# A change to a kernel

A Trainium2 kernel in Tile. Each change is traced through the code before it is run; then its result is given, and at the end why.

## The inputs

From the reference program:

~~~python
D_MODEL = 1024
BATCH = 1
SEQ = 512
DEPTH = 2
CHUNK = 64
N_META = 16
N_HEADS_A = 8
HEAD_DIM = 64
D_A = N_HEADS_A * HEAD_DIM
N_IDX_HEADS = 8
IDX_DIM = HEAD_DIM
TOPK_MAX = 256
POOL_WINDOWS = (2, 4, 8, 16)
N_POOL_GROUPS = len(POOL_WINDOWS)
D_B = D_MODEL // 2
POOL_GROUP_DIM = D_B // N_POOL_GROUPS
Q_BLOCK = 128
ROPE_THETA = 10000.0
EPS = 1e-6
NEG_INF = -1e30
IN_WIDTHS = (D_A, HEAD_DIM, HEAD_DIM, D_A, D_B, D_B, N_IDX_HEADS * IDX_DIM, IDX_DIM, N_IDX_HEADS, 2 * D_MODEL)
D_IN = sum(IN_WIDTHS)
kernel_name = 'hybrid_dsa_pool_gated_block'
_drawn_inputs = setup_inputs
def setup_inputs(seed: int = 0) -> dict:
    key = jax.random.key(seed)
    ks = jax.random.split(key, 12)
    def nrm(k, shape, scale):
        return scale * jax.random.normal(k, shape, jnp.float32)
    return {
        'x': nrm(ks[0], (BATCH, SEQ, D_MODEL), 1.0),
        'meta_tokens': nrm(ks[1], (N_META, D_MODEL), 1.0),
        'norm_gain': 1.0 + nrm(ks[2], (DEPTH, D_MODEL), 0.05),
        'w_in': nrm(ks[3], (DEPTH, D_MODEL, D_IN), D_MODEL ** -0.5),
        'q_norm_gain': 1.0 + nrm(ks[4], (DEPTH, HEAD_DIM), 0.05),
        'k_norm_gain': 1.0 + nrm(ks[5], (DEPTH, HEAD_DIM), 0.05),
        'pool_w': nrm(ks[6], (DEPTH, N_POOL_GROUPS, POOL_GROUP_DIM, POOL_GROUP_DIM), POOL_GROUP_DIM ** -0.5),
        'pool_b': nrm(ks[7], (DEPTH, D_B), 0.02),
        'pool_scale': 1.0 + nrm(ks[8], (DEPTH, D_B), 0.1),
        'w_branch_a': nrm(ks[9], (DEPTH, D_A, D_MODEL), D_A ** -0.5),
        'w_branch_b': nrm(ks[10], (DEPTH, D_B, D_MODEL), D_B ** -0.5),
        'w_out': nrm(ks[11], (DEPTH, D_MODEL, D_MODEL), D_MODEL ** -0.5),
    }
def setup_inputs(seed=0):
    import zlib
    import numpy as np
    out = dict(_drawn_inputs(seed))
    spreads = {}
    factors = {'q_norm_gain': 8.0, 'k_norm_gain': 8.0, 'pool_b': 6.016}
    for name, (base, spread) in spreads.items():
        noise = np.random.default_rng([zlib.crc32(name.encode()), seed]).standard_normal(out[name].shape)
        drawn = base * np.exp(spread * noise) if base else spread * noise
        out[name] = jnp.asarray(drawn.astype(out[name].dtype))
    for name, factor in factors.items():
        out[name] = (out[name] * factor).astype(out[name].dtype)
    return out
~~~

## The kernel

This version passes the check below. Parts that the changes do not touch are left out, as marked.

~~~python
from collections import deque
from contextlib import ExitStack, nullcontext
import concourse.bass as bass
import concourse.tile as tile
from concourse import mybir
from concourse._compat import with_exitstack
F32 = mybir.dt.float32
F32R = mybir.dt.float32r
AF = mybir.ActivationFunctionType
OP = mybir.AluOpType
AX = mybir.AxisListType
D = 1024
KT = D // 128
T = 528
# ... lines 15 to 23 left out
NCOL = 968
LB = 6
PB = 4
# ... lines 27 to 43 left out
class Metered:
    def __init__(self, engine, cost):
        self.engine, self.cost, self.us = engine, cost, 0.0
    def __getattr__(self, name):
        fn = getattr(self.engine, name)
        def call(*a, **k):
            self.us += self.cost(name, *a)
            return fn(*a, **k)
# ... lines 52 to 70 left out
def tile_block(ctx: ExitStack, tc: tile.TileContext, x, meta, w_in, pool_w, w_a, w_b, w_out, rows, hgain, c_tab, out):
    nc = tc.nc
    act, gp = nc.scalar, nc.gpsimd
    pe, dve = Metered(nc.tensor, pe_cost), Metered(nc.vector, dve_cost)
    one = ctx.enter_context(tc.tile_pool(name="one", bufs=1))
    wpool = ctx.enter_context(tc.tile_pool(name="wpool", bufs=2))
    tmp = ctx.enter_context(tc.tile_pool(name="tmp", bufs=2))
    psum = ctx.enter_context(tc.tile_pool(name="psum", bufs=4, space=bass.MemoryType.PSUM))
    ctx.enter_context(tc.manual_schedule(engines={mybir.EngineType.PE, mybir.EngineType.DVE}))
    def f(ap):
        return ap.bitcast(F32)
    BANKS = {"d": 3, "a": 4, "v": 1}
    def bank(tag, dt=F32):
        return psum.tile([128, 512], dt, tag=tag, name=tag, bufs=BANKS[tag])
    def w_rows(w, c0, cols):
        return w.rearrange("(k p) e -> p k e", p=128)[:, :, c0:c0 + cols]
    chunks = []
# ... lines 88 to 99 stand in the diff
        mixed |= set(range(len(chunks), len(chunks) + 8))
        chunks += [[(wi[:, :, c:c + 256], 0)] for c in (*mb, 2760, 3016, 3272, 3528)]
        chunks += [[(w_rows(w_a[l], c, 512), 0)] for c in (0, 512)]
        chunks += [[(w_rows(w_out[l], c, 256), 0)] for c in (0, 256, 512, 768)]
    W = {"load": 0, "prep": 0, "use": 0}
    raws, ready = {}, {}
    def w_place():
        c = W["load"]
        W["load"] += 1
        kt = chunks[c][0][0].shape[1]
        raws[c] = [wpool.tile([128, kt // 2, 2048 // kt], F32, tag="raw", name="raw", bufs=4) for s in range(2)]
        return c
    def w_fetch(c, s):
        kt = chunks[c][0][0].shape[1]
        for src, o in chunks[c]:
            nc.sync.dma_start(raws[c][s][:, :, o:o + src.shape[2]], src[:, s * kt // 2:(s + 1) * kt // 2, :])
    def w_load():
        if W["load"] < len(chunks):
# ... lines 118 to 127 left out
    def w_tile():
        return wpool.tile([128, 1024], F32R, tag="w", name="w", bufs=8)
    def w_prep_enqueue(casts_first=False, after=None):
        c = W["prep"]
        if c >= len(chunks):
            return
        W["prep"] += 1
        kt = chunks[c][0][0].shape[1]
# ... lines 136 to 142 left out
        parts = ready[c] = ([], [])
        def split(which):
            t = w_tile()
            if c in turned:
                parts[which].extend(t.rearrange("p (a k e) -> p k a e", a=2, k=4)[:, k] for k in range(4))
                return t.rearrange("p (a h d) -> p a h d", a=2, d=32)
            t = t.rearrange("p (k e) -> p k e", e=cols)
            parts[which].extend(t[:, k] for k in range(kt // 2))
            return t
        def raw_of(s):
            return raws[c][s].rearrange("p k (h a d) -> p a (k h) d", a=2, d=32) if c in turned else raws[c][s]
        his = {}
        def high(s):
            his[s] = split(0)
            act.copy(his[s], raw_of(s))
# ... lines 158 to 162 left out
        def second():
            low(0)
            high(1)
        def minus(s):
            t = split(1)
            act.activation(t, raws[c][s], AF.Copy, scale=-1.0)
            gp.dma_start(t, raws[c][s], accum_op=OP.add)
        def plus(s):
            t = split(0)
            act.copy(t, raws[c][s])
# ... lines 173 to 175 left out
        def highs():
            with tc.issue_after(after) if after else nullcontext():
# ... lines 178 to 183 left out
        else:
            prep_q.extend((lambda: high(0), second, lambda: low(1)))
    def mixed_prep(c):
# ... lines 187 to 190 left out
        def hi(n):
            t = w_tile().rearrange("p (s k e) -> p s k e", s=2, k=4)
            ops[n] = t
            act.copy(t[:, 0], blk[src[n]])
# ... lines 195 to 200 left out
        def i1():
            lo("a11")
            mix(dve, "a11", "a11", "a21", OP.subtract)
            hi("a12")
        def i2():
            lo("a12")
            blk["s2"] = tmp.tile([128, 544], F32, tag="L", name="s2", bufs=LB)[:, :512].rearrange(
                "p (k e) -> p k e", k=4)
            mix(dve, "s2", "a22", "a11", OP.subtract)
            mix(dve, "a21", "a21", "a22", OP.add)
        def i3():
            hi("s2")
        def i4():
            lo("s2")
            mix(dve, "a12", "a12", "s2", OP.subtract)
# ... lines 216 to 229 left out
        def counted(fn):
            def item():
                fn()
# ... lines 233 to 235 left out
        return [counted(fn) for fn in (i0, i1, i2, i3, i4, i5, i6, i7, i8)]
# ... lines 237 to 250 left out
    def later(fn, n=2):
        pend.append((count[0] + n, fn))
# ... lines 253 to 282 left out
        while spare[0] > 0 and sel:
            before = dve.us
            try:
                next(sel[0])
            except StopIteration:
                sel.popleft()
            spare[0] -= dve.us - before
        seen[1] = dve.us
    def flush():
        while pend:
            pend.popleft()[1]()
    def drain():
        while fill:
            pump()
    consts = one.tile([128, NCOL], F32, name="consts")
# ... lines 298 to 304 stand in the diff
    ones = one.tile([128, 1], F32, name="ones")
    dve.memset(ones, 1.0)
    act.activation(warm, ones, AF.Exp)
    idle = tmp.tile([128, 544], F32R, tag="L", name="idle", bufs=LB)
    gp.memset(f(idle), 0.0)
    gp.tensor_copy(idle[:, :512], f(idle[:, :512]))
    def spin(n):
        ps = bank("d")
        for _ in range(n):
            pe.matmul(ps[:, :512], idle[:, :128], idle[:, :512], start=True, stop=True)
# ... lines 315 to 324 stand in the diff
    dma(gains, bass.AP(tensor=hgain.tensor, offset=hgain.offset + 128, ap=[[0, 128], [64, 2], [1, 64]]))
    for h in range(4):
        dma(gq[32 * h:32 * h + 32].rearrange("p l a -> p (l a)"),
            bass.AP(tensor=hgain.tensor, offset=hgain.offset, ap=[[1, 32], [32, 4]]))
    w_fetch(kv, 1)
    for s in range(2):
        w_fetch(first, s)
    for t in range(2, 4):
        dma(xt[:, t, :], x[0, t * 128:(t + 1) * 128, :])
    ident = consts[:, 0:128]
    rect = consts[:, 128:192].rearrange("p (g c) -> p g c", g=4)
    repl = consts[:16, 192:320]
    hmask = consts[:, 320:328]
    ctab = consts[:, 328:648].rearrange("p (t d) -> p t d", t=5)
    stab = consts[:, 648:968].rearrange("p (t d) -> p t d", t=5)
    identr = one.tile([128, 128], F32R, name="identr")
    act.copy(identr, ident)
# ... lines 342 to 345 left out
    RES = [one.tile([128, KT, T], F32, tag="R", name="res")]
    dram = ctx.enter_context(tc.tile_pool(name="dram", bufs=1, space=bass.MemoryType.DRAM))
    KK = one.tile([128, 2, T], F32R, name="KK")
    KI = {}
    V = one.tile([128, 4, 64], F32, name="V")
    VM = one.tile([16, 64], F32, name="VM")
    wab = one.tile([128, 4, NH], F32, name="wab")
    wsg = one.tile([128, 4, NH], F32, name="wsg")
    CS = one.tile([128, 2, T], F32, name="CS")
    heads4 = one.tile([128, 4], F32, name="heads4")
    alt = one.tile([128, 1], F32, name="alt")
    BV = one.tile([128, 4, 2, 64], F32, name="BV")
    RQ = one.tile([128, 4, NH], F32, name="RQ")
    qm = one.tile([128, NH, 16], F32R, name="qm")
    rqm = one.tile([128, 1], F32, name="rqm")
    NR = one.tile([128, 4, NH], F32, name="NR")
    def small(n, name):
        return tmp.tile([128, n], F32, tag=f"sm{n}", name=name, bufs=6)
    def sheet(n, name):
        if n > HB:
# ... lines 366 to 372 stand in the diff
            gp.memset(alt[32 * h:32 * h + 32], 2.0 * (h % 2) - 1.0)
        for c, tab in enumerate((ctab, stab)):
            for ts_ in ((0, 1, 2), (3, 4)):
                tp = bank("a")
                a = TOK[ts_[0]][0]
                for t in ts_:
                    s, m = TOK[t]
                    for o in (0, 64):
                        pe.matmul(tp[o:o + 64, s - a:s - a + m], tab[:m, t], ident[:m, :m], start=True, stop=True)
                e = s + m
                act.activation(CS[:, c, a:e], tp[:, :e - a], AF.Copy, scale=alt if c else 1.0)
    def inv_rms(o, i, eng=gp):
        half = mhalf[:o.shape[0], :1].to_broadcast(list(o.shape))
        if i is not None:
            eng.tensor_scalar(o, i, EPS, None, op0=OP.add)
        gp.tensor_tensor(o, o, half, op=OP.pow)
    hhi = one.tile([128, KT, T], F32R, name="hhi")
    hlo = one.tile([128, KT, T], F32R, name="hlo")
    H = hhi, hlo
    NF = [None]
    def norm_half(l, hf, rstd, lag=1, pool=(1, 3, 5, 7)):
        a, n = (0, HB) if hf == 0 else (HB, T - HB)
# ... lines 395 to 398 left out
        if hf == 0:
            NF[0] = [one.tile([128, 4, T], F32, tag=tag, name="nf") for tag in ("Ahi", "Alo")]
        nf = [NF[0][k // 4][:, k % 4, a:a + n] for k in range(KT)]
        for k in range(KT + lag):
            if k < KT:
# ... lines 404 to 406 left out
                end = act.copy(hhi[:, k, a:a + n], t)
            if k >= lag:
                j = k - lag
                (gp if j in pool else dve).tensor_sub(hlo[:, j, a:a + n], nf[j], f(hhi[:, j, a:a + n]))
        return end.ins
    def plain_mm(ps, t, k, raw):
        s, m = TOK[t]
        pe.matmul(ps[:m, :KV], NF[0][k // 4][:, k % 4, s:s + m], raw[k // 4][:, k % 4, :KV], start=k == 0,
                  stop=k == KT - 1)
    def plain_trio(raw, mid):
        pss = [bank("v"), bank("d"), bank("d")]
        for k in range(KT):
# ... lines 419 to 421 left out
        for k in range(KT):
            plain_mm(pss[0], 0, k, raw)
        return pss
    def plain_group(t, raw):
        ps = bank("d")
        for k in range(KT):
# ... lines 428 to 431 left out
    def dense(w, mt_, a, n, rhs=H, kt=KT, late=False, turn=False):
        ps = bank("d")
        def part(wk):
            if turn:
                return wk[:, mt_]
            return wk[:, mt_ * 128:(mt_ + 1) * 128]
        steps = [(w[0], r, k) for k in range(kt) for r in rhs] + [(w[1], rhs[0], k) for k in range(kt)]
        if late:
            steps.sort(key=lambda e: e[1] is rhs[1])
        parts = max(n * kt // 1024, 1)
        for e, (ww, r, k) in enumerate(steps):
            pe.matmul(ps[:, :n], part(ww[k]), r[:, k, a:a + n], start=e == 0, stop=e == len(steps) - 1)
            if (e + 1) % (len(steps) // parts) == 0 and e + 1 < len(steps):
                (group_done if (e + 1) * 4 // len(steps) == 2 and parts == 4 else half_done)()
        return ps
    def kv_post(l, t, ps):
        s, m = TOK[t]
        p2 = ps[:m, :256].rearrange("p (g c) -> p g c", g=2)[:, :, 0:64]
        sq = tmp.tile([128, 64], F32, tag="tt", name="sq", bufs=TB)
# ... lines 451 to 454 left out
        t1 = tmp.tile([128, HB], F32, tag="tt", name="t1", bufs=TB)
        t2 = tmp.tile([128, HB], F32, tag="tt", name="t2", bufs=TB)
        v1 = t1[:m, :128].rearrange("p (g d) -> p g d", g=2)
        kg = t2[:m, 128:256].rearrange("p (g d) -> p g d", g=2)
        act.copy(kg[:, 1], p2[:, 1])
        dve.tensor_tensor(kg[:, 0], p2[:, 0], gains[:m, l], op=OP.mult)
        dve.tensor_tensor(t2[:m, :128].rearrange("p (g a d) -> p g a d", g=2, a=2),
                          kg.rearrange("p g (a d) -> p g a d", a=2)[:, :, ::-1, :],
                          stab[:m, t].rearrange("p (a d) -> p a d", a=2)[:, None].to_broadcast([m, 2, 2, 32]), op=OP.mult)
        dve.tensor_tensor(v1, kg, ctab[:m, t, None, :].to_broadcast([m, 2, 64]), op=OP.mult)
        if t:
            act.activation(V[:, t - 1, :], ps[:, 64:128], AF.Copy, scale=0.5)
            act.activation(wab[:, t - 1], ps[:, 192:200], AF.Abs, scale=IDX_SCALE)
            act.activation(wsg[:, t - 1], ps[:, 192:200], AF.Sign, scale=-1.0 if t == 1 else 1.0)
        else:
            act.activation(VM, ps[:m, 64:128], AF.Copy, scale=0.5)
            def meta_values():
                rp = bank("a")
                pe.matmul(rp[:, :64], repl, VM, start=True, stop=True)
                for h in range(NH):
# ... lines 475 to 481 stand in the diff
            dve.tensor_scalar(t1[:m, :64], t1[:m, :64], rk[:m], None, op0=OP.mult)
            act.copy(k4[:, :, 0], b1)
        def third():
            dve.tensor_sub(k4[:, :, 1], b1, f(k4[:, :, 0]))
        def trans():
            tp = bank("a", F32R)
            for j in range(4):
                pe.transpose(tp[:, j * 128:j * 128 + m], ks[:m, j, :], identr[:m, :m])
            t4 = f(tp).rearrange("p (g j c) -> p g j c", g=2, j=2)
            act.copy(KK[:, :, s:s + m], t4[:, 0, :, :m])
            act.copy(KI[0][:, :, s:s + m], t4[:, 1, :, :m])
# ... lines 493 to 506 stand in the diff
                sq[b] = tmp.tile([128, HB], F32, tag="tt", name="sq", bufs=TB)[:, :n]
                act.activation(sq[b], ps[:, :n], AF.Square, scale=HD ** -0.5)
# ... lines 509 to 533 stand in the diff
            sp = bank("a")
            for x_ in range(2):
                o = TOK[1 + 2 * hf + x_][0] - a
                pe.matmul(sp[:, 4 * x_:4 * x_ + 4], sq[0][:, o:o + 128], heads4, start=True, stop=True)
            r = RQ[:, 2 * hf:2 * hf + 2, 4 * g:4 * g + 4]
            dve.tensor_scalar(r, sp[:, :8].rearrange("p (t h) -> p t h", t=2), EPS, None, op0=OP.add)
            gp.tensor_tensor(r, r, mhalf[:, :, None].to_broadcast([128, 2, 4]), op=OP.pow)
            if a == 0:
                qm2 = tmp.tile([128, 4, 16], F32, tag="qm2", name="qm2", bufs=1)
                dve.tensor_tensor(qm2, heads4[:, :, None].to_broadcast([128, 4, 16]),
                                  sq[0][:, None, 0:16].to_broadcast([128, 4, 16]), op=OP.mult)
                def meta_norms():
                    sp = bank("a")
                    o = slice(64 * g, 64 * g + 64)
                    pe.matmul(sp[o, 0:1], qm2.rearrange("p h c -> p (h c)"), ones, start=True, stop=True)
# ... lines 549 to 567 stand in the diff
            group_done()
    SC = {}
    def index_steps(i, g, qS):
        n = NK[i]
        for hh in range(4):
            h = 4 * g + hh
            r = tmp.tile([128, 544], F32, tag="L", name="r", bufs=LB)
            for o, w in KPARTS[i]:
                ps = bank("a")
                pe.matmul(ps[:, :w], qS[:, hh, :], KI[0][:, 0, o:o + w], start=True, stop=False)
                pe.matmul(ps[:, :w], qS[:, hh, :], KI[0][:, 1, o:o + w], start=False, stop=True)
                e = min(w, n - o)
                act.activation(r[:, n - 1::-1] if i == 0 else r[:, o:o + e], ps[:, :e], AF.Relu,
                               scale=wab[:, i, h:h + 1])
            later(lambda h=h, r=r: accumulate(i, h, r), 1)
            yield
    def accumulate(i, h, r):
        n = NK[i]
        if h == 0:
            SC[i] = tmp.tile([128, n], F32, tag=f"sc{i}", name=f"sc{i}", bufs=1)
            dve.tensor_scalar(SC[i], r[:, :n], wsg[:, i, 0:1], 0.0, op0=OP.mult, op1=OP.add)
        else:
            dve.scalar_tensor_tensor(SC[i], r[:, :n], wsg[:, i, h:h + 1], SC[i], op0=OP.mult, op1=OP.add)
        if h == NH - 1:
# ... lines 592 to 595 left out
            if i % 2:
                sel.append(topk_steps([i - 1, i]))
# ... lines 598 to 616 left out
    def attention(ensure):
        st, pvs, pms, turned = {}, {}, {}, []
        def logits(u):
            i, j = divmod(u, 4)
            if j == 0:
                ensure(i)
                pms[i] = tmp.tile([128, NH, 16], F32, tag="pm", name="pm")
                dve.tensor_scalar(NR[:, i], RQ[:, i], -1.0, None, op0=OP.mult)
            st[u] = []
            for hh in range(2):
                h = 2 * j + hh
                qS = QS[i, h // 4][:, h % 4, :]
                for pi, (o, w) in enumerate(KPARTS[i]):
# ... lines 630 to 632 left out
                    st[u].append((hh, pi, o, w, ps))
        def soft(u):
# ... lines 635 to 637 left out
            L = {}
            for hh, pi, o, w, ps in st[u]:
                if pi == 0:
                    L[hh] = tmp.tile([128, 544], F32, tag="L", name="lt", bufs=LB)
                e = min(w, n - o)
                dve.tensor_tensor_reduce(L[hh][:, o:o + e], ps[:, :e], SC[i][:, n - 1::-1] if i == 0 else SC[i][:, o:o + e], 1.0,
                                         3e38 if pi == 0 else mn[:, hh:hh + 1], op0=OP.add, op1=OP.min,
                                         accum_out=mn[:, hh:hh + 1])
            dve.tensor_tensor(mn, mn, RQ[:, i, 2 * j:2 * j + 2], op=OP.mult)
            for hh in range(2):
                h = 2 * j + hh
                act.activation(L[hh][:, :n], L[hh][:, :n], AF.Exp, scale=NR[:, i, h:h + 1], bias=mn[:, hh:hh + 1],
                               accum_out=sm[:, hh:hh + 1])
            st[u] = L, sm
        def scale(u):
            i, j = divmod(u, 4)
            n = NK[i]
            L, sm = st[u]
            rs = small(2, "rs")
            dve.reciprocal(rs, sm)
            for hh in range(2):
                act.activation(L[hh][:, 16:n], L[hh][:, 16:n], AF.Copy, scale=rs[:, hh:hh + 1])
                (gp if j < 3 else dve).tensor_scalar(pms[i][:, 2 * j + hh, :], L[hh][:, 0:16], rs[:, hh:hh + 1], None, op0=OP.mult)
            st[u] = L
        def turn(u):
            i = u // 4
            L = st[u]
            pts = []
            for b0 in range(1, i + 2, 2):
                bs = [b for b in (b0, b0 + 1) if b <= i + 1]
                tp = bank("a")
                for x_, b in enumerate(bs):
                    for p in range(2):
                        c = (2 * x_ + p) * 128
                        pe.transpose(tp[:, c:c + 128], L[p][:, TOK[b][0]:TOK[b][0] + 128], ident)
                pt = ptile("pt")[:, :512].rearrange("p (a c) -> p a c", a=4)
                act.copy(pt[:, :2 * len(bs)], tp[:, :256 * len(bs)].rearrange("p (a c) -> p a c", c=128))
                pts.append((bs, pt))
            st[u] = pts
        def values(u):
# ... lines 678 to 680 left out
            for bs, pt in st.pop(u):
                for x_, b in enumerate(bs):
# ... lines 683 to 685 left out
        def meta_turn(i):
            tp = bank("a")
            pe.transpose(tp[:, :128], pms[i].rearrange("p h c -> p (h c)"), ident)
            pt = tmp.tile([128, 128], F32, tag="ptm", name="ptm", bufs=1)
            act.copy(pt, tp[:, :128])
# ... lines 691 to 695 left out
        def gated(i):
# ... lines 697 to 699 left out
            split_q.append((s, 128))
        for u in range(-1, 17):
# ... lines 702 to 708 left out
            if u >= 1:
                turned.append(u - 1)
                if u % 4 == 0 or (u > 8 and u % 2 == 0):
                    while turned:
                        values(turned.pop(0))
# ... lines 714 to 723 left out
    def meta_attn():
        ps = bank("a")
# ... lines 726 to 731 left out
        lt = tmp.tile([128, 544], F32, tag="L", name="lt", bufs=LB)
# ... lines 733 to 743 left out
        pt = ptile("pt")[:, :128].rearrange("p (a b c) -> p a b c", a=4, b=2)
        act.copy(pt[:16], tp[:16, :128].rearrange("p (a b c) -> p a b c", a=4, b=2))
# ... lines 746 to 752 left out
        split_q.append((0, 16))
        yield
    def sums_of_h(l, s0, n2):
        ts_ = one.tile([128, 2, 2, 4, T // 2], F32R, tag="R", name="hsum")
# ... lines 757 to 760 left out
        def sums(g):
            k = slice(2 * g, 2 * g + 2)
            a0, a1, b0, b1 = nf[0][:, k, c0], nf[0][:, k, c1], nf[1][:, k, c0], nf[1][:, k, c1]
            dve.tensor_tensor(a0, a1, a0, op=OP.subtract)
            dve.tensor_tensor(a1, b1, a1, op=OP.subtract)
            dve.tensor_tensor(b1, b1, a0, op=OP.subtract)
            dma(far[:, 0, g], a0)
            act.copy(ts_[:, 1, 0, k, :n2], a1)
            act.copy(ts_[:, 0, 0, k, :n2], b1)
        def lows(g):
            k = slice(2 * g, 2 * g + 2)
            a1, b0, b1 = nf[0][:, k, c1], nf[1][:, k, c0], nf[1][:, k, c1]
            dve.tensor_tensor(b0, b0, b1, op=OP.subtract)
            dma(far[:, 1, g], b0)
# ... lines 775 to 777 left out
        def fetch(w, g):
            if (w, g) == (0, 1):
                back[w, g] = [(slice(k, k + 1), sheet(n2, "hsheet")[:, None, :n2]) for k in (2, 3)]
            else:
                t = tmp.tile([128, T], F32, tag="B", name="hsheet", bufs=8) if w == 0 else sheet(T, "hsheet")
                back[w, g] = [(slice(2 * g, 2 * g + 2), t[:, :2 * n2].rearrange("p (k c) -> p k c", k=2))]
            for k, t in back[w, g]:
                dma(t, far[:, w, g, k.start - 2 * g:k.stop - 2 * g])
        def high(w, g):
            if w == 0 and not t1_:
                t1_.append(one.tile([128, 2, 4, T // 2], F32R, tag="Alo", name="hsum1"))
            for k, t in back[w, g]:
                act.copy(H[0][:, k, c1] if w else t1_[0][:, 0, k, :n2], t)
# ... lines 791 to 795 left out
        late = deque([lambda: fetch(1, 0), lambda: fetch(1, 1), lambda: high(1, 0), lambda: low(1, 0),
# ... lines 797 to 811 left out
        return early, late, last_sum, operands
    ROLES = [(0, 1, 2), (2, 0, 1), (1, 2, 0)]
    NEEDS = {"a11": 1, "a12": 2, "s2": 4, "s1": 5, "s3": 6, "s4": 7, "a22": 8}
    def mix_gates(zb, ta, s0, n2, operands, splits, alos):
        base = popped[0] - progress[W["use"]]
        for q in range(8):
# ... lines 818 to 824 left out
            def product(ps, name, start):
# ... lines 826 to 828 left out
                for k in range(4):
                    for e, (x, y) in enumerate(((0, 0), (0, 1), (1, 0))):
# ... lines 831 to 837 left out
            def gate(eh, t, src, in_sheet):
                j = 2 * q + eh
                cs = slice(s0 + t * n2, s0 + (t + 1) * n2)
                if q < 4:
                    th = src if in_sheet else sheet(n2, "th")[:, :n2]
                    act.activation(th, src, AF.Tanh, scale=0.5)
                    d = zb[:, j, cs]
                    later(lambda: dve.scalar_tensor_tensor(d, th, 1.0, d, op0=OP.add, op1=OP.mult), 2)
                else:
                    act.activation(ta[j - KT][:, cs], src, AF.Tanh, scale=0.5)
            def total(eh, t, ps, part):
                o = sheet(n2, "c")[:, :n2]
                dve.tensor_tensor(o, ps[:, :n2], part, op=OP.add)
                gate(eh, t, o, True)
            def out(ps, name):
                o = sheet(n2, name)[:, :n2]
                act.copy(o, ps[:, :n2])
                return o
            if q >= 4:
                for j in (2 * q - KT, 2 * q + 1 - KT):
                    ta[j] = tmp.tile([128, T], F32, tag="B", name="ta", bufs=8)
# ... lines 859 to 886 left out
    def x_half(hf, after=None):
        a, n = (0, HB) if hf == 0 else (HB, T - HB)
        ts_ = (0, 1, 2) if hf == 0 else (3, 4)
        for t in ts_:
            s, m = TOK[t]
            src = mt if t == 0 else xt[:, t - 1, :]
            with tc.issue_after(after) if after else nullcontext():
                squared = act.activation(junk[:m], src, AF.Square, scale=D ** -0.5, accum_out=ss0[:m, t:t + 1]).ins
        for c in (slice(0, 2), slice(2, 3)) if hf == 0 else (slice(3, 5),):
            inv_rms(rstd[:, c], ss0[:, c])
        for t in ts_:
            s, m = TOK[t]
            src = mt if t == 0 else xt[:, t - 1, :]
            kk = KT if t == 0 else 4
            for k0 in range(0, KT, kk):
                tp = bank("v" if t == 0 else "a")
                if (t, k0) == (1, 0):
                    spin(2)
                for k in range(kk):
                    c = (k0 + k) * 128
                    pe.transpose(tp[:, k * m:(k + 1) * m], src[:, c:c + 128], ident[:m, :m])
# ... lines 908 to 918 stand in the diff
    for l in range(2):
        full = [(0, 0, HB, 0), (1, HB, T - HB, 0)]
        halves = full if l == 0 else [(1, 16, T - 16, 0)]
        KI[0] = one.tile([128, 2, T], F32R, tag="C", name="KI")
        rate[0] = R_IDX
        def index_queries(hf, g, w, between=None):
            qi = [tmp.tile([128, 4, 128], F32R, tag="B", name="qi", bufs=8) for _ in range(2)]
            query_pair(l, g, hf, w, False, qi, between)
            for x_ in range(2):
                later(lambda x_=x_: fill.append(index_steps(2 * hf + x_, g, qi[x_])), FI - 1)
        kv = W["use"] + 1
        pss = plain_trio(raws[kv], hooks[0])
        if l == 0:
            w_prep_enqueue(True)
        w = chunk()
        W["use"] += 1
        if l == 0:
            x_half(1, halved)
# ... lines 937 to 956 left out
        kept = dram.tile([128, KT, T], F32, name=f"kept{l}")
        def keep(t):
            for k in (2 * t, 2 * t + 1):
                dma(kept[:, k, :], RES[0][:, k, :])
        for hf in range(2):
            index_queries(hf, 1, w, lambda b, hf=hf: keep(2 * hf + b))
        s0, n2 = (0, T // 2) if l == 0 else (16, (T - 16) // 2)
        early, late, last_sum, operands = sums_of_h(l, s0, n2)
        def queries(g):
            w = chunk()
            for hf in range(2):
                dst = [tmp.tile([128, 4, 128], F32R, tag="B", name="qq", bufs=8) for _ in range(2)]
                QS[2 * hf, g], QS[2 * hf + 1, g] = dst
                query_pair(l, g, hf, w, True, dst)
        sb = one.tile([128, 4, T], F32, tag="D", name="silb")
        for c in range(2):
            w = chunk()
            for mi in range(2):
                j = 2 * c + mi
                for hf, a, n, o in halves:
                    ps = dense(w, mi, a, n)
                    th = sheet(n, "th")
                    act.activation(th[:, :n], ps[:, :n], AF.Tanh, scale=0.5)
                    later(lambda th=th, ps=ps, j=j, a=a, n=n: dve.scalar_tensor_tensor(
                        sb[:, j, a:a + n], th[:, :n], 1.0, ps[:, :n], op0=OP.add, op1=OP.mult), 1)
# ... lines 982 to 987 stand in the diff
        mlo = one.tile([128, 4, T], F32R, tag="Alo", name="mlo")
        def finish(j, u, cur):
            dve.scalar_tensor_tensor(cur[:, 16:544], cur[:, 16:544], 1.0 / (2 << j), u[:, 16:544], op0=OP.mult,
                                     op1=OP.subtract)
        def mix(j, u, pj, l=l, pw=pw, sb=sb, mhi=mhi, mlo=mlo, halves=halves):
            b = parT[:, 16 + 4 * l + j:17 + 4 * l + j]
            s = psc[:, 4 * l + j:4 * l + j + 1]
            pss = []
            for hf, a, n, o in halves:
                ps = bank("a")
                pe.matmul(ps[:, :n], pw[:, j, :], pj[:, 16 + a:16 + a + n], start=True, stop=True)
                pss.append(ps)
            def second():
                for (hf, a, n, o), ps in zip(halves, pss):
                    d = sb[:, j, a:a + n]
                    dve.scalar_tensor_tensor(d, ps[:, :n], b, d, op0=OP.add, op1=OP.mult)
                    act.activation(mhi[:, j, a:a + n], d, AF.Copy, scale=s)
            def third():
                for hf, a, n, o in halves:
                    dve.scalar_tensor_tensor(mlo[:, j, a:a + n], sb[:, j, a:a + n], s, f(mhi[:, j, a:a + n]),
                                             op0=OP.mult, op1=OP.subtract)
            later(second, 1)
            later(third, 2)
        drain()
        for c in (1, 0):
            w = chunk()
            for mi in (1, 0):
                j = 2 * c + mi
                u = tmp.tile([128, 544], F32, tag="L", name="u", bufs=LB)
                gp.memset(u[:, 0:16], 0.0)
                for hf, a, n, o in full:
                    ps = dense(w, mi, a, n)
                    act.copy(u[:, 16 + a:16 + a + n], ps[:, :n])
                    group_done()
                cur, other = u, None
                for e in range(j + 1):
                    d = 1 << e
                    lo_ = 2 * d - 1
                    nxt = other if other is not None else tmp.tile([128, 544], F32, tag="L", name="us", bufs=LB)
                    gp.tensor_tensor(nxt[:, lo_:544], cur[:, lo_:544], cur[:, lo_ - d:544 - d], op=OP.add)
                    other = cur if cur is not u else None
                    cur = nxt
# ... lines 1030 to 1038 stand in the diff
            w = chunk()
            for mi in range(2):
                j = 2 * c + mi
                for hf, a, n, o in halves:
                    ps = dense(w, mi, a, n)
                    th = sheet(n, "th")
                    act.activation(th[:, :n], ps[:, :n], AF.Tanh, scale=0.5)
                    later(lambda th=th, ps=ps, j=j, a=a, n=n: dve.scalar_tensor_tensor(
                        sa[:, j, a:a + n], th[:, :n], 1.0, ps[:, :n], op0=OP.add, op1=OP.mult), 1)
                    group_done()
        queries(1)
        def attend():
            def ensure(i):
                while len(sel) > (1 if i < 2 else 0):
                    try:
                        next(sel[0])
                    except StopIteration:
                        sel.popleft()
# ... lines 1057 to 1062 stand in the diff
            late.popleft()()
        late.appendleft(lambda: None)
        for c in range(2):
            w = chunk()
            if c == 1:
                hold[0] = 5
            for mi in range(4):
                j = 4 * c + mi
                for hf, a, n, o in halves:
                    ps = dense(w, mi, a, n, (mhi, mlo), 4)
                    act.copy(zb[:, j, a:a + n], ps[:, :n])
                    if late and (l == 1 or hf):
                        late.popleft()()
                    group_done() if hf else half_done()
        hold[0] = 10 ** 6
        last_sum()
        ahi = one.tile([128, 4, T], F32R, tag="Ahi", name="ahi")
        alo = one.tile([128, 4, T], F32R, tag="Alo", name="alo")
        alo_q = []
        def splits():
            while split_q:
                a, n = split_q.pop(0)
                act.copy(ahi[:, :, a:a + n], sa[:, :, a:a + n])
                alo_q.append((a, n))
# ... lines 1087 to 1090 left out
        mix_gates(zb, ta, s0, n2, operands, splits, alos)
# ... lines 1092 to 1095 left out
        for c in range(2):
            w = chunk()
            for mi in range(4):
                j = 4 * c + mi
                for hf, a, n, o in (halves if l == 0 else [(0, 16, HB - 16, 0), (1, HB, T - HB, 0)]):
                    ps = dense(w, mi, a, n, (ahi, alo), 4, True)
                    d = ta[j][:, a:a + n]
                    dve.scalar_tensor_tensor(d, d, 1.0, ps[:, :n], op0=OP.add, op1=OP.mult)
                    dve.tensor_add(d, d, zb[:, j, a:a + n])
                    act.copy(hhi[:, j, a:a + n], d)
                    if j < KT - 1:
                        gp.tensor_sub(hlo[:, j, a:a + n], d, f(hhi[:, j, a:a + n]))
                    else:
                        dve.tensor_sub(hlo[:, j, a:a + n], d, f(hhi[:, j, a:a + n]))
                    if hf:
                        group_done()
                if c == 0:
                    if mi == 0:
                        RES[0] = one.tile([128, KT, T], F32, tag="R", name="res")
                    for k in (2 * mi, 2 * mi + 1):
                        dma(RES[0][:, k, :], kept[:, k, :])
        if l == 0:
            sq = tmp.tile([128, 544], F32, tag="L", name="sqs", bufs=LB)
            mm = one.tile([128, 5], F32, name="msq")
# ... lines 1120 to 1126 stand in the diff
                        act.activation(sq[:, a:a + n], d, AF.Square, scale=D ** -0.5)
                    elif j < KT - 1:
                        t = tmp.tile([128, HB], F32, tag="tt", name="tq", bufs=TB)
                        act.activation(t[:, :n], d, AF.Square, scale=D ** -0.5)
                        gp.tensor_tensor(sq[:, a:a + n], sq[:, a:a + n], t[:, :n], op=OP.add)
                    else:
                        t = last[hf] = tmp.tile([128, HB], F32, tag="tt", name="tl", bufs=TB)
                        act.activation(t[:, :n], d, AF.Square, scale=D ** -0.5)
                    group_done()
            last = {}
            def stats(hf):
                sp = bank("a")
                for t in ((0, 1, 2) if hf == 0 else (3, 4)):
                    s, m = TOK[t]
                    o = s - hf * HB
# ... lines 1142 to 1144 left out
                for m, cc in ((16, slice(0, 1)), (128, slice(1, 3))) if hf == 0 else ((128, c),):
                    dve.tensor_scalar(mm[:m, cc], sp[:m, cc], EPS, None, op0=OP.add)
                inv_rms(mm[:, c], None)
            for c in range(2):
                w = chunk()
                for mi in range(2):
                    out_group(w, mi, 2 * c + mi, halves)
# ... lines 1152 to 1154 left out
            for hs in (halves[:1], halves[1:]):
                for c, w in ((2, w2), (3, w3)):
                    for mi in range(2):
                        out_group(w, mi, 2 * c + mi, hs)
                    if c == 2 and hs[0][0] == 1:
                        w_prep_enqueue()
                if hs[0][0] == 0:
                    later(lambda: stats(0), 1)
                    later(lambda: norm_half(1, 0, mm, LAG2), 2)
            hooks = {0: lambda: stats(1), 1: lambda: norm_half(1, 1, mm, LAG3)}
        else:
            for c in range(4):
                w = chunk()
                for t in range(1, 5):
                    s, m = TOK[t]
                    hf = 0 if t <= 2 else 1
                    o = s - hf * HB
                    tp = bank("a")
                    for b in range(2):
                        pe.transpose(tp[:, b * 128:(b + 1) * 128], RES[0][:, 2 * c + b, s:s + 128], ident)
# ... lines 1175 to 1184 stand in the diff
                    group_done()
_INS = ['x', 'meta_tokens', 'w_in', 'pool_w', 'w_branch_a', 'w_branch_b', 'w_out']
_OUT = (1, 512, 1024)
_INV_FREQ = [
    0x3f800000, 0x3f3ff911, 0x3f0ff59a, 0x3ed7e89b, 0x3ea1e89b, 0x3e72d423, 0x3e361887, 0x3e088d77,
    0x3dcccccd, 0x3d99940d, 0x3d6655c2, 0x3d2cba15, 0x3d0186e3, 0x3cc2434f, 0x3c91ad39, 0x3c5a7bf2,
    0x3c23d70a, 0x3bf5b9b0, 0x3bb8449c, 0x3b8a2e77, 0x3b4f3e38, 0x3b1b690d, 0x3ae91528, 0x3aaec98e,
    0x3a83126f, 0x3a44948c, 0x3a136a16, 0x39dd1725, 0x39a5cb60, 0x3978a815, 0x393a7753, 0x390bd472]
def _tables():
    import numpy as np
    inv = np.array(_INV_FREQ, np.uint32).view(np.float32)
    ang = (np.arange(T, dtype=np.float32)[:, None] * inv[None, :]).astype(np.float64)
    cos, sin = np.cos(ang), np.sin(ang)
    c = np.concatenate([cos, cos], axis=1)
    s = np.concatenate([-sin, sin], axis=1)
# ... lines 1200 to 1206 left out
    for t, (a, n) in enumerate(TOK):
# ... lines 1208 to 1210 left out
def kernel(**inputs):
# ... lines 1212 to 1220 left out
    for name, a in given:
        arrays[f"in_{name}_dram"] = a
        args.append(nc.dram_tensor(f"in_{name}_dram", a.shape, mybir.dt.from_np(a.dtype), kind="ExternalInput").ap())
    args.append(nc.dram_tensor("out_0_dram", _OUT, F32, kind="ExternalOutput").ap())
# ... lines 1225 to 1228 left out
~~~

## The check

Each version is built for the chip and then run in the instruction-level simulator with its race detector on. The run must end, and the outputs must be finite and agree with the reference within bounds. A version can fail by a data race, a semaphore race, a deadlock, NaN or inf, wrong values, a read of memory that it has not written, or a refusal by the build. The simulator fills memory that was never written with NaN and refuses most reads of bytes that still belong to an earlier tile. Tile gives a tile its slot at its first write; tiles of one tag take their slots in the order in which the code first writes them, while other ready work may be reordered; a deadlock over slots is found when the kernel is built.

## Change 1, to the kernel above

~~~diff
--- before.py
+++ after.py
@@ -88,12 +88,12 @@
     mixed, by_dma, plain, turned = set(), set(), set(), set()
     for l in range(2):
         wi = w_rows(w_in[l], 0, w_in.shape[2])
-        turned |= {len(chunks) + i for i in (0, 2, 7, 10)}
+        turned |= {len(chunks) + i for i in (0, 2, 5, 10)}
         chunks.append([(wi[:, :, 2176:2432], 0)])
         plain.add(len(chunks))
         chunks.append([(wi[:, :, 512:640], 0), (wi[:, :, 2688:2816], 128)])
         mb = [3784, 4040, 4296, 4552]
-        order = [2432, 1664, 1920, 1408, 1152, 0, 640, 896, 256]
+        order = [2432, 1664, 1920, 0, 1408, 1152, 640, 896, 256]
         chunks += [[(wi[:, :, c:c + 256], 0)] for c in order]
         chunks += [[(w_rows(w_b[l], c, 512), 0)] for c in (0, 512)]
         by_dma |= set(range(len(chunks) - 10, len(chunks))) - turned
@@ -298,7 +298,11 @@
     par = one.tile([32, 128], F32, name="par")
     start = one.tile([128, 2, D], F32, tag="D", name="start")
     junk, mt = start[:, 0, :], start[:16, 1, :]
-    act.dma_start(consts[:, :128], c_tab[:, :128])
+    dma = nc.sync.dma_start
+    xt = one.tile([128, 4, D], F32, tag="C", name="xt")
+    dma(consts[:, :128], c_tab[:, :128])
+    dma(xt[:, 0, :], x[0, 0:128, :])
+    dma(xt[:, 1, :], x[0, 128:256, :])
     act.dma_start(mt, meta)
     act.dma_start(par, rows)
     warm = one.tile([128, 1], F32, name="warm")
@@ -315,10 +319,6 @@
     spin(W0)
     gains = one.tile([128, 2, 64], F32, name="gains")
     gq = one.tile([128, 2, 2], F32, name="gq")
-    xt = one.tile([128, 4, D], F32, tag="C", name="xt")
-    dma = nc.sync.dma_start
-    dma(xt[:, 0, :], x[0, 0:128, :])
-    dma(xt[:, 1, :], x[0, 128:256, :])
     first, kv = w_place(), w_place()
     w_fetch(kv, 0)
     dma(consts[:, 128:], c_tab[:, 128:])
@@ -366,7 +366,7 @@
             return tmp.tile([128, 544], F32, tag="L", name=name, bufs=LB)
         return tmp.tile([128, HB], F32, tag="tt", name=name, bufs=TB)
     def ptile(name, dt=F32):
-        return tmp.tile([128, 512], dt, tag="P", name=name, bufs=PB)
+        return tmp.tile([128, 544], dt, tag="P", name=name, bufs=PB)
     def turned_tables():
         dve.tensor_tensor(heads4, hmask[:, ::2], hmask[:, 1::2], op=OP.add)
         for h in range(4):
@@ -475,7 +475,7 @@
                     dve.tensor_scalar(BV[:, h // 2, h % 2, :], rp[:, :64], hmask[:, h:h + 1], None, op0=OP.mult)
             later(meta_values, 3)
         gp.tensor_tensor(t1[:m, :128], t1[:m, :128], t2[:m, :128], op=OP.add)
-        ks = ptile("ks", F32R)[:, :512].rearrange("p (j c) -> p j c", j=4)
+        ks = tmp.tile([128, 544], F32R, tag="L", name="ks", bufs=LB)[:, :512].rearrange("p (j c) -> p j c", j=4)
         k4 = ks[:m].rearrange("p (g a) (b d) -> p g a b d", g=2, b=2)
         b1 = v1[:, :, None, :].to_broadcast([m, 2, 2, 64])
         def second():
@@ -493,14 +493,15 @@
         later(second, 1)
         later(third, 2)
         later(trans, 4)
+    fetched = [None]
     def query_pair(l, g, hf, w, normed, dst, between=None):
         a, n = (HB, T - HB) if hf else (0, HB) if normed and l == 0 else (16, HB - 16)
         M, sq = [None, None], [None, None]
         via = dram.tile([128, 4, n], F32, name=f"via{l}{g}{hf}{int(normed)}")
         rows_of = via.rearrange("(s a d) h t -> s h d a t", s=2, a=2)
         def first(b, ps):
-            m = M[b] = tmp.tile([128, 544], F32, tag="L", name="turned", bufs=LB)[:, :2 * n].rearrange(
-                "p (c n) -> p c n", c=2)
+            M[b] = ptile("turned", F32R)[:, :2 * n].rearrange("p (c n) -> p c n", c=2)
+            m = f(M[b])
             p2 = ps[:, None, :n].to_broadcast([128, 2, n])
             if normed:
                 dve.scalar_tensor_tensor(m, p2, gq[:, l, b:b + 1], CS[:, :, a:a + n], op0=OP.mult, op1=OP.mult)
@@ -509,25 +510,21 @@
             else:
                 dve.tensor_tensor(m, p2, CS[:, :, a:a + n], op=OP.mult)
             if b:
-                gp.tensor_tensor(M[0][:, 0], M[0][:, 0], m[:, 1], op=OP.subtract)
-                gp.tensor_tensor(M[0][:, 1], M[0][:, 1], m[:, 0], op=OP.add)
-        parts = []
-        def part(name):
-            if 2 * n > 512:
-                return tmp.tile([128, 544], F32R, tag="L", name=name, bufs=LB)
-            return ptile(name, F32R)
+                v = f(M[0])
+                with tc.issue_after(fetched[0]) if fetched[0] else nullcontext():
+                    gp.tensor_tensor(v[:, 0], v[:, 0], m[:, 1], op=OP.subtract)
+                    gp.tensor_tensor(v[:, 1], v[:, 1], m[:, 0], op=OP.add)
+        def write(s):
+            for h in range(4):
+                dma(rows_of[s, h], f(M[1 - s][32 * h:32 * h + 32]))
         def second():
-            t = part("qhi")[:, :2 * n].rearrange("p (c n) -> p c n", c=2)
-            parts.append(t)
-            act.copy(t, M[0])
+            act.copy(M[1], f(M[0]))
+            write(0)
             if normed:
                 dve.tensor_add(sq[0], sq[0], sq[1])
         def third():
-            t = part("qlo")[:, :2 * n].rearrange("p (c n) -> p c n", c=2)
-            for h in range(4):
-                dma(rows_of[0, h], f(parts[0][32 * h:32 * h + 32]))
-            dve.tensor_sub(t, M[0], f(parts[0]))
-            parts.append(t)
+            dve.tensor_sub(M[0], f(M[0]), f(M[1]))
+            write(1)
             if normed:
                 norms()
         def norms():
@@ -549,19 +546,16 @@
                     dve.tensor_scalar(rqm[o], sp[o, 0:1], EPS, None, op0=OP.add)
                 later(meta_norms, 1)
         def fourth():
-            for h in range(4):
-                dma(rows_of[1, h], f(parts[1][32 * h:32 * h + 32]))
-        def fifth():
             todo = [(dst[x_], TOK[1 + 2 * hf + x_][0] - a, 128) for x_ in range(2)]
             if a == 0:
                 todo.append((qm[:, 4 * g:4 * g + 4], 0, 16))
             for d, o, m in todo:
-                gp.dma_start(d, via[:, :, o:o + m])
+                fetched[0] = gp.dma_start(d, via[:, :, o:o + m]).ins
         for b in range(2):
             ps = dense(w, b, a, n, turn=True)
             later(lambda b=b, ps=ps: first(b, ps), 1)
             if b:
-                for k, fn in enumerate((second, third, fourth, fifth)):
+                for k, fn in enumerate((second, third, fourth)):
                     later(fn, 2 + k)
             if between:
                 between(b)
@@ -908,11 +902,11 @@
                 with tc.issue_after(squared):
                     (act.copy if (t, k0) in ((2, 0), (3, 4), (4, 4)) else dve.tensor_copy)(
                         RES[0][:, k0:k0 + kk, s:s + m], tp[:, :kk * m].rearrange("p (k c) -> p k c", k=kk))
+    x_half(0)
     tp = bank("d")
     pe.transpose(tp[:, :32], par, ident[:32, :32])
     dve.tensor_copy(parT, tp[:, :32])
     dve.tensor_scalar(psc, parT[:, 24:32], 0.5, None, op0=OP.mult)
-    x_half(0)
     halved = norm_half(0, 0, rstd, KT, ())
     gp.tensor_scalar(gains, gains, -0.125, None, op0=OP.mult)
     hooks = {0: lambda: None}
@@ -982,6 +976,7 @@
                     group_done()
                     if hf and early:
                         early.popleft()()
+        queries(0)
         pw = tmp.tile([128, 4, 128], F32, tag="B", name="pw", bufs=8)
         nc.sync.dma_start(pw, pool_w[l].rearrange("g c d -> c g d"))
         mhi = one.tile([128, 4, T], F32R, tag="Ahi", name="mhi")
@@ -1030,9 +1025,7 @@
                 gp.tensor_tensor(cur[:, 16:32], cur[:, 16:32], rect[:, j, :], op=OP.mult)
                 later(lambda j=j, u=u, cur=cur: finish(j, u, cur), UF + j // 2)
                 later(lambda j=j, u=u, cur=cur: mix(j, u, cur), UF + 1 + j // 2)
-        zb = one.tile([128, KT, T], F32, tag="C", name="zb")
         ta = {}
-        queries(0)
         sa = one.tile([128, 4, T], F32, tag="D", name="sila")
         SIL["a"] = sa
         for c in range(2):
@@ -1057,6 +1050,7 @@
             yield from attention(ensure)
             if l == 0:
                 yield from meta_attn()
+        zb = one.tile([128, KT, T], F32, tag="C", name="zb")
         fill.append(attend())
         rate[0] = R_ATT[l]
         for _ in range(2):
@@ -1120,7 +1114,7 @@
             dve.memset(mm, 1.0)
             def out_group(w, mi, j, halves):
                 for hf, a, n, o in halves:
-                    ps = dense(w, mi, a, n)
+                    ps = dense(w, mi, a, n, late=j == hf == 0)
                     d = RES[0][:, j, a:a + n]
                     dve.scalar_tensor_tensor(d, ps[:, :n], 0.5, d, op0=OP.mult, op1=OP.add)
                     if j == 0:
@@ -1175,10 +1169,12 @@
                     rt = tmp.tile([128, HB], F32, tag="tt", name="rt", bufs=TB)
                     act.copy(rt[:, :256], tp[:, :256])
                     ps = bank("d")
-                    for k in range(KT):
-                        for jj, (h, ww) in enumerate(((hhi, w[0]), (hhi, w[1]), (hlo, w[0]))):
-                            pe.matmul(ps[:, :256], h[:, k, s:s + m], ww[k], start=k == 0 and jj == 0,
-                                      stop=k == KT - 1 and jj == 2)
+                    steps = [(jj, k) for k in range(KT) for jj in range(3)]
+                    if c == 0 and t == 1:
+                        steps.sort(key=lambda e: e[0] == 2)
+                    for e, (jj, k) in enumerate(steps):
+                        h, ww = ((hhi, w[0]), (hhi, w[1]), (hlo, w[0]))[jj]
+                        pe.matmul(ps[:, :256], h[:, k, s:s + m], ww[k], start=e == 0, stop=e == len(steps) - 1)
                     ot = tmp.tile([128, HB], F32, tag="tt", name="ot", bufs=TB)
                     dve.scalar_tensor_tensor(ot[:, :256], ps[:, :256], 0.5, rt[:, :256], op0=OP.mult, op1=OP.add)
                     nc.sync.dma_start(out[0, s - 16:s + 112, c * 256:(c + 1) * 256], ot[:, :256])
~~~

### Trace

1. Hunks in order.
   - `turned` becomes {0,2,5,10} and `order` is permuted, so query columns 0 move to chunk 5.
   - `xt` and `dma` move earlier, and the first load of `consts` goes to the sync DMA; tag "C".
   - `ptile` goes from 512 to 544 columns; tag "P".
   - `ks` moves from "P" to "L".
   - `query_pair` uses F32R tiles `M` from "P", splits high and low in place, writes `via` one stage earlier, drops one stage and adds `issue_after(fetched[0])`.
   - `x_half(0)` moves before the `par` transpose.
   - `queries(0)` moves ahead of the pool chunks; tags "P", "B", "tt" and bank "a".
   - `zb` is created later; tag "C".
   - `late=` ordering is used in `out_group`, and the layer 1 output matmuls are reordered; bank "d".

2. Chunk indices. Chunk 0 is 2176 and chunk 1 is kv. The new order gives 2:2432, 3:1664, 4:1920, 5:0, 6:1408, 7:1152, 8:640, 9:896, 10:256. Use order: index queries take 0 and 2, `silb` takes 3 and 4, `queries(0)` takes 5. The pool loop `for c in (1, 0)` takes 6 (1408, c=1) and 7 (1152, c=0), `sila` takes 8 and 9, `queries(1)` takes 10. The turned chunks are exactly the four query chunks. `by_dma` is a range minus `turned`, so it follows. Columns and layouts agree.

3. Start-up. `dma` and `xt` are bound before their first use, and `ident` is read from `consts[:, :128]`, which the sync DMA writes. The full 16 columns of the `par` transpose still follow the par load by tile dependency. `xt` precedes `KI` in tag "C", as the code writes them. Nothing is read unwritten.

4. `query_pair` data. For n = 272, 2n = 544 fits the new `ptile`; for n = 256, 512 fits. `first(1)` on gpsimd reads M[1] and updates M[0]; `second` does `act.copy(M[1], f(M[0]))`, ordered after that read by the tile history. `write(0)` sends M[1] (high) to s=0. `third` does `dve.tensor_sub(M[0], f(M[0]), f(M[1]))`, same addresses in and out, and `write(1)` sends M[0] (low) to s=1. `fourth` reads `via` after both writes are traced, and it stays a gpsimd DMA, where the Trainium skill's DMA page puts casting transfers. Values are right.

5. "P" slots. Can the third pair's M[0] come before the first pair's release? With the first pair's second group at count c, `third` fires at c+3, while the third pair's `first(0)` fires at c+4. Four buffers hold two pairs, so this closes. `ks` in "L" lives from lag 1 to lag 4; five such tiles plus `idle` make six. The "P" growth is 4 × 128 = 512 bytes; `TB` is left out, so no total can be formed.

6. `issue_after`. Does an edge point forward? `fetched[0]` holds None or an instruction already traced. In `queries(0)`, pair B's `first(1)` fires before pair A's `fourth`, so it still names an index-query fetch. No new gpsimd cycle appears there.

7. Tag "B" with the earlier `queries(0)`. The `pw` DMA is traced at once, while the `qq` fetches are still pending. All need slots of `qi`, which are freed by `index_steps` matmuls. No PE or DVE instruction before those depends on `qq`. Afterwards `pw` plus four `qq` occupy five of eight slots. It closes.

8. What stood where `queries(0)` was removed? It supplied four groups between the pool loop and the `sila` loop. Tag "D" lives in pool `one`, whose `bufs=1`: `start`, then `silb`, then `sila`. So `sila` cannot receive its first write until the last access of `silb`.

9. The last accesses of `silb`. For the last pool feature block, j = 0 (c = 0, mi = 0), let the count after its second `group_done()` be y. `later(... mix(j, u, cur), UF + 1 + j // 2)` fires at y+UF+1. `mix` then calls `later(second, 1)` and `later(third, 2)`, so `second` (writes `sb[:, j]` on DVE, read by ACT) fires at y+UF+2. `third` (DVE reads `sb[:, j]` into `mlo`) fires at y+UF+3. `UF` is left out; any non-negative lag gives y+3 or later.

10. The first write of `sila`. After the change the code goes directly to `w = chunk()`, `dense(w, mi, a, n)`, and `later(... scalar_tensor_tensor(sa[:, j, a:a + n], ...), 1)`, followed by `group_done()`. It is registered at count y and fires at y+1. If the half step also advanced the count, registration would be at y+1 and firing at y+2, still below y+3. If the queue is popped only from its head, `mix` is popped first, but it appends `second` and `third` behind the `sa` item already queued. Each reading traces the DVE write of `sa` before `third`.

11. Can the scheduler swap them? `tc.manual_schedule(engines={PE, DVE})` fixes the DVE order as traced. The `sa` write waits for the "D" slot; the slot waits for `third` (and `second`) of j = 0; both stand behind the `sa` write on DVE. That is a closed cycle. Before the change, the four `queries(0)` groups put the `sa` write at y+5, and `third` at y+UF+3 precedes it for a small `UF`. The hunk shows every line between the `mix` registration and the loop, and no `flush()` or `drain()` is among them. The body of `chunk()` is left out; nothing printed makes it empty the lagged queue, and the lags in every loop would lose their purpose if it did.

12. Remaining places. `zb` is first written after `drain()` and therefore after all `KI` reads. The reordered layer 1 accumulation covers 24 products with `start` on e = 0 and `stop` on e = 23. In `out_group`, `late` is true only for j = 0 and hf = 0, and it sorts the same set of products. These close.

13. Weighing. The data paths of the new query split hold, and the slot counts in "P" and "B" close. The one open fault is tag "D": `sila`'s first DVE write is traced ahead of the last DVE reads and writes of `silb` in a single slot, already in layer 0 and on every schedule. It is expected to be found as a slot deadlock when the kernel is built. The residual doubt is the omitted helper bodies.

Verdict before the run: it deadlocks (chance of passing: 8 in 100).

### Result

The version deadlocked.

~~~text
DeadlockException: Deadlock detected!
Tile res_4498 (needed by I-4499, InstDMACopy from kernel.py::1110) is waiting for a slot of tag 'R' of pool 'one' (bufs=1); all of that tag's slots are held by hsum_837.
Tile w_2063 (needed by I-2064, InstTensorCopy from kernel.py::157) is waiting for a slot of tag 'w' (without tag= or offset=, a tile's tag is its name) of pool 'wpool' (bufs=8); all of that tag's slots are held by w_1724, w_1763, w_1810, w_1852, w_1904, w_1948, w_1985, w_2025.
Tile sila_1867 (needed by I-1903, InstTensorScalarPtr from kernel.py::51) is waiting for a slot of tag 'D' of pool 'one' (bufs=1); all of that tag's slots are held by silb_839.
Tile raw_2133 (needed by I-2135, InstDMACopy from kernel.py::115) is waiting for a slot of tag 'raw' (without tag= or offset=, a tile's tag is its name) of pool 'wpool' (bufs=4); all of that tag's slots are held by raw_1854, raw_1855, raw_2027, raw_2028.
If the tiles on a line above must be live at the same time, raise bufs= for their tag or give some of them another tag.
  line 1221, in kernel: with tile.TileContext(nc) as tc:
~~~

## Trying a fix

Steps 9 to 11 found it: `sila_1867`, first written by I-1903, waits for the single 'D' slot held by `silb_839`, whose last DVE accesses are traced later. The lagged pool work must be emitted before `sila`; `flush()` does so and keeps `queries(0)` early.

~~~diff
--- before.py
+++ after.py
@@ -1027,4 +1027,5 @@
                 later(lambda j=j, u=u, cur=cur: mix(j, u, cur), UF + 1 + j // 2)
         ta = {}
+        flush()
         sa = one.tile([128, 4, T], F32, tag="D", name="sila")
         SIL["a"] = sa
~~~

`flush()` runs until the queue is empty, so it also emits the `second` and `third` that `mix` appends. Every DVE access of `silb` then precedes the first `sila` write, in both layers. Several `mix` calls may meet on bank "a", but their readers wait only for earlier matmuls, so the four slots recycle. The 'R', 'w' and 'raw' lines look like consequences. A second fault in the new query timing or in the left-out helpers remains the main risk. Chance of passing: 80 in 100.

The patched version passed the check.

The run confirms that emitting the lagged work before `sila` closes the deadlock in both layers, and that the "R", "w" and "raw" waits disappear with it; the patched version was not run on a chip. The patch cures the fault and keeps every line of the change. It gives up the lag of the last pool blocks: `mix` now stands on PE ahead of the `sila` matmuls.

## Why change 1 failed

A one-slot tag passes on only after the old tile's last access. Where that access and the new tile's first write stand on one engine under `manual_schedule`, the access must therefore be traced first. The rule comes from `bufs=1` of pool `one` and the fixed order of DVE. Before the change, the four groups of `queries(0)` stood between the two loops and let the lagged work run out first.

On a chip. The build stops while the instructions are being ordered, so no program exists and nothing reaches a chip.

The trace in hindsight. Steps 8 to 11 decided it, and they hold. One step is false. Step 3 says "The full 16 columns of the `par` transpose"; the code has `tp[:, :32]` and `ident[:32, :32]`, so there are 32 columns. Step 11 rested on the left-out body of `chunk()` and on an unprinted "small `UF`"; the result settles that nothing empties the lagged queue in time. The patched version keeps all the hunks that steps 3 to 7 and 12 closed and passes, so the first fault hid no second one.

To carry over. When a block of matmul groups is moved out from between two users of a one-slot tag, count the groups against the `later` lags. Where both stand on one engine whose order is fixed, the old tile's last access must be traced before the new tile's first write. For a tag with more slots, once all of them are held, one holder's last access must come before the new tile's first write.
